# A change to a kernel

A Trainium2 kernel in Tile. Each change is traced through the code before it is run; then its result is given, and at the end why.

## The inputs

From the reference program:

~~~python
D_MODEL = 2048
BATCH = 1
SEQ = 256
DEPTH = 2
GRID_W = 64
CTX_LEN = 256
MIX_WIDTH = D_MODEL
A_HEAD_DIM = 128
A_WIDTH = D_MODEL // 2
A_HEADS = A_WIDTH // A_HEAD_DIM
B_HEADS = 4
B_VAL_WIDTH = D_MODEL // 2
B_VAL_DIM = B_VAL_WIDTH // B_HEADS
B_KEY_WIDTH = B_VAL_WIDTH // 2
B_KEY_DIM = B_KEY_WIDTH // B_HEADS
GATE_RANK = 16
GLA_GATE_TEMP = 16.0
C_HEAD_DIM = 128
C_HEADS = D_MODEL // (2 * C_HEAD_DIM)
C_VAL_DIM = 2 * C_HEAD_DIM
Q_BLOCK = 128
CHUNK = 32
ROPE_BASE = 10000.0
EPS = 1e-6
N_EVEN = (DEPTH + 1) // 2
N_ODD = DEPTH // 2
EVEN_IN_WIDTH = 4 * A_WIDTH + 2 * B_KEY_WIDTH + B_VAL_WIDTH + 2 * GATE_RANK + MIX_WIDTH
ODD_IN_WIDTH = 4 * MIX_WIDTH
kernel_name = "hybrid_hgrn2_gla_diffattn_dit"
_drawn_inputs = setup_inputs
def setup_inputs(seed: int = 0) -> dict:
    key = jax.random.key(seed)
    ks = jax.random.split(key, 20)
    f32 = jnp.float32
    D = D_MODEL
    def nrm(k, shape, scale):
        return jax.random.normal(k, shape, f32) * scale
    return {
        "x": nrm(ks[0], (BATCH, SEQ, D), 1.0),
        "c": nrm(ks[1], (BATCH, D), 1.0),
        "ctx": nrm(ks[2], (BATCH, CTX_LEN, D), 1.0),
        "c_ctx": nrm(ks[3], (D,), 1.0),
        "norm_gain": 1.0 + nrm(ks[4], (DEPTH, D), 0.02),
        "w_ada": nrm(ks[5], (DEPTH, D, 3 * D), 0.5 * D ** -0.5),
        "b_ada": nrm(ks[6], (DEPTH, 3 * D), 0.02),
        "lb_logits": nrm(ks[7], (DEPTH + 1, A_WIDTH), 0.1),
        "w_in_even": nrm(ks[8], (N_EVEN, D, EVEN_IN_WIDTH), D ** -0.5),
        "w_a2": nrm(ks[9], (N_EVEN, 2, GATE_RANK, B_KEY_WIDTH), GATE_RANK ** -0.5),
        "b_a2": nrm(ks[10], (N_EVEN, 2, B_KEY_WIDTH), 0.1),
        "a_out_gain": 1.0 + nrm(ks[11], (N_EVEN, A_HEAD_DIM), 0.02),
        "b_out_gain": 1.0 + nrm(ks[12], (N_EVEN, B_VAL_DIM), 0.02),
        "w_out_even": nrm(ks[13], (N_EVEN, MIX_WIDTH, D), MIX_WIDTH ** -0.5),
        "w_in_odd": nrm(ks[14], (N_ODD, D, ODD_IN_WIDTH), D ** -0.5),
        "q_norm_gain": 1.0 + nrm(ks[15], (N_ODD, C_HEAD_DIM), 0.02),
        "k_norm_gain": 1.0 + nrm(ks[16], (N_ODD, C_HEAD_DIM), 0.02),
        "lambda_qk": nrm(ks[17], (N_ODD, 4, C_HEAD_DIM), 0.1),
        "c_out_gain": 1.0 + nrm(ks[18], (N_ODD, C_VAL_DIM), 0.02),
        "w_out_odd": nrm(ks[19], (N_ODD, MIX_WIDTH, D), MIX_WIDTH ** -0.5),
    }
def setup_inputs(seed=0):
    import zlib
    import numpy as np
    out = dict(_drawn_inputs(seed))
    spreads = {}
    factors = {'norm_gain': 7.25,
     'lb_logits': 8.0,
     'b_a2': 8.0,
     'a_out_gain': 8.0,
     'b_out_gain': 8.0,
     'q_norm_gain': 8.0,
     'k_norm_gain': 8.0,
     'c_out_gain': 8.0}
    for name, (base, spread) in spreads.items():
        noise = np.random.default_rng([zlib.crc32(name.encode()), seed]).standard_normal(out[name].shape)
        drawn = base * np.exp(spread * noise) if base else spread * noise
        out[name] = __import__('jax').numpy.asarray(drawn.astype(out[name].dtype))
    for name, factor in factors.items():
        out[name] = (out[name] * factor).astype(out[name].dtype)
    return out
~~~

## The kernel

This version passes the check below. Parts that the changes do not touch are left out, as marked.

~~~python
import math
from contextlib import ExitStack, nullcontext
import concourse.bass as bass
import concourse.tile as tile
from concourse import mybir
from concourse._compat import with_exitstack
F32 = mybir.dt.float32
F32R = mybir.dt.float32r
BF16 = mybir.dt.bfloat16
I32 = mybir.dt.int32
AF = mybir.ActivationFunctionType
ALU = mybir.AluOpType
AX = mybir.AxisListType
PSUM = bass.MemoryType.PSUM
P = 128
D = 2048
KT = D // P
T = 512
NL = 256
SUB = 32
EPS = 1e-6
LAM_INIT = 0.8 - 0.6 * math.exp(-0.3 * 1)
ATT_SCALE = 128 ** -0.5
V_GAIN = 0
V_BADA = V_GAIN + 2 * KT
V_LB = V_BADA + 2 * 48
V_BA2 = V_LB + 24
V_AG = V_BA2 + 8
V_BG = V_AG + 1
V_QG = V_BG + 2
V_KG = V_QG + 1
V_LAM = V_KG + 1
V_CG = V_LAM + 4
NV = V_CG + 2
CHUNKS = ((0,), (1,), (2, 3), (4, 5), (6, 7), (8, 9), (10, 11), (12, 13), (14, 15))
WAVE_BUFS = 1
SQ_TAGS = ("wh", "wl", "ar", "wh", "wl", "ar", "wh", "wl")
SQ_ENDS = (3, 7, 11, 13, 14, 15)
ADA_BUFS = 8
DOT_BUFS = 3
FILL = ((), tuple((p, 2) for p in range(6)), (), ((0, 4),), ((2, 6),), ((3, 8),), ((4, 8),), ((5, 8),), ((0, 8),))
GLA_WAITS = (4, 2, 2, 3)
NORM_WAITS = {"k": 2, "q": 3}
ATT_WAITS = (6, 2, 3, 2, 2, 2)
RAW_BUFS = 3
WH_BUFS = 3
WL_BUFS = 3
LNEXP = "natural_log_exp_and_others"
SCR_ODD = 6
U_GATE = 84
Y_GATE = 11
Y_STOP = 16
RATES = (0.3, 1.0, 0.4, 1.2, 1.5)
def view(t, off, *dims):
    return bass.AP(t.tensor, t.offset + off, [tuple(t.ap[0])] + [tuple(d) for d in dims])
@with_exitstack
def dit_two_layers(ctx: ExitStack, tc, xT, cc, crow, vecs, w_as, w_as3, w_ad, w_ab, w_wv, w_wq, w_e, w_zz, w_a2, w_eo, w_o, w_oo,
                   consts, rope, masks, outT):
    nc = tc.nc
    pe, act, dve, pool = nc.tensor, nc.scalar, nc.vector, nc.gpsimd
    cp = ctx.enter_context(tc.tile_pool(name="const", bufs=1))
    hp = ctx.enter_context(tc.tile_pool(name="h", bufs=1))
    rp = ctx.enter_context(tc.tile_pool(name="res", bufs=1))
    wp = ctx.enter_context(tc.tile_pool(name="w", bufs=3))
    accp = ctx.enter_context(tc.tile_pool(name="acc", bufs=4, space=PSUM))
    auxp = ctx.enter_context(tc.tile_pool(name="aux", bufs=4, space=PSUM))
    def acc(name):
        return accp.tile([P, T], F32, tag="acc", name=name)
    def aux(name):
        return auxp.tile([P, T], F32, tag="aux", name=name)
    sc = cp.tile([P, KT, 2], F32, name="sc")
    nc.sync.dma_start(sc, cc)
    vec = cp.tile([P, NV], F32, name="vec")
    nc.sync.dma_start(vec, vecs)
    cst = cp.tile([P, 258], F32, name="cst")
    nc.sync.dma_start(cst, consts)
    ident = cst[:, 0:128]
    ones = cst[:, 128:256]
    sel = cst[:, 256:258]
    msk = cp.tile([P, 160], I32, name="msk")
    ones_r = cp.tile([P, P], F32R, name="ones_r")
    act.copy(ones_r, ones)
    epsc = cp.tile([P, 1], F32, name="epsc")
    pool.memset(epsc, EPS)
    mod = cp.tile([P, 2, 48, 2], F32, name="mod")
    gs = cp.tile([P, 2, KT, 2], F32, name="gs")
    part = cp.tile([P, 64, 2, 2], F32, name="part")
    rstd = cp.tile([P, T], F32, name="rstd")
    pace, lows = [None], [None]
    def split(src, dst_hi, dst_lo, eng=None):
        act.copy(dst_hi, src)
        r = (eng or dve).tensor_sub(dst_lo, src, dst_hi.bitcast(F32))
        lows[0] = r.ins
        if eng is None:
            pace[0] = r.ins
    def sum_squares(ps, srcs, width, sqs, hi, lo, wait=2):
        for i, (src, sq) in enumerate(zip(srcs, sqs)):
            act.activation(sq, src, AF.Square)
            if i:
                dve.tensor_tensor(sqs[0], sqs[0], sq, ALU.add)
        act.copy(hi.bitcast(F32R), sqs[0])
        dve.scalar_tensor_tensor(lo.bitcast(F32R), sqs[0], EPS * len(srcs), hi, ALU.add, ALU.subtract)
        yield wait
        pe.matmul(ps[:, :width], ones_r, hi.bitcast(F32R), start=True, stop=False)
        pe.matmul(ps[:, :width], ones_r, lo.bitcast(F32R), start=False, stop=True)
    def load(src, name):
        raw = wp.tile([P, 1024], F32, tag="raw", name=name, bufs=RAW_BUFS)
        n = src.shape[-1]
        nc.sync.dma_start(raw[:, :n], src)
        return raw[:, :n]
    def load_split(src, name, eng=None, raw=None):
        raw = load(src, "raw" + name) if raw is None else raw
        n = raw.shape[-1]
        wh = wp.tile([P, 1024], F32R, tag="wh", name="wh" + name, bufs=WH_BUFS)[:, :n]
        wl = wp.tile([P, 1024], F32R, tag="wl", name="wl" + name, bufs=WL_BUFS)[:, :n]
        split(raw, wh, wl, eng)
        return wh, wl
    live = []
    def tick(n=1):
        for _ in range(n):
            for t in list(live):
                t[1] -= 1
                if t[1] == 0:
                    live.remove(t)
                    start(t[0])
    def start(g):
        n = next(g, "end")
        if n != "end":
            live.append([g, n or 2])
    def flush():
        while live:
            tick()
    def gains(layer, k0, n):
        g = gs[:, layer, k0:k0 + n, :]
        dve.tensor_scalar(g, mod[:, layer, KT + k0:KT + k0 + n, :], 1.0, None, ALU.add)
        dve.tensor_tensor(g, g, view(vec, V_GAIN + layer * KT + k0, (1, n), (0, 2)), ALU.mult)
    def bada(layer, f0, n, ncond):
        return view(vec, V_BADA + layer * 48 + f0, (1, n), (0, ncond))
    table = {"set": None, "last": None}
    def fn(name, out, in_, func, **kw):
        if table["last"] is None:
            r = act.activation(out, in_, func, **kw)
        elif name == LNEXP and table["set"] != LNEXP:
            with tc.issue_after(table["last"]):
                pre = act.preload_act_table_set(LNEXP)
            with tc.issue_after(pre.ins):
                r = act.activation(out, in_, func, **kw)
        else:
            with tc.issue_after(table["last"]):
                r = act.activation(out, in_, func, **kw)
        table["last"], table["set"] = r.ins, name
    def refine(r, ss_ps, n, width, t):
        dve.scalar_tensor_tensor(t[:, :width], ss_ps[:, :width], -0.5 / n, r[:, :width], ALU.mult, ALU.mult)
        dve.tensor_tensor(t[:, :width], t[:, :width], r[:, :width], ALU.mult)
        dve.scalar_tensor_tensor(r[:, :width], t[:, :width], 1.5, r[:, :width], ALU.add, ALU.mult)
    def rstd_from(ss_ps, n, width, name, scr, tag="scr", bufs=3, eps=None):
        r = scr.tile([P, T], F32, tag=tag, name=name, bufs=bufs)
        fn(LNEXP, r[:, :width], ss_ps[:, :width], AF.Ln, scale=1.0 / n, bias=0.0 if eps is None else eps)
        fn(LNEXP, r[:, :width], r[:, :width], AF.Exp, scale=-0.5)
        return r
    hb, hh, hl, xt = [None] * KT, [None] * KT, [None] * KT, [None] * KT
    segs = (slice(0, NL), slice(NL, T))
    def new_h(layer, k):
        hb[k] = hp.tile([P, 2, T], F32R, tag=f"h{k}", name=f"h{layer}_{k}")
        hh[k], hl[k] = hb[k][:, 0, :], hb[k][:, 1, :]
    def make_h(layer, k, c, t, rstd):
        seg, shift = segs[c], mod[:, layer, k, c:c + 1]
        dve.scalar_tensor_tensor(t, xt[k][:, seg], gs[:, layer, k, c:c + 1], rstd[:, seg], ALU.mult, ALU.mult)
        made[0] = act.activation(hh[k][:, seg], t, AF.Identity, bias=shift).ins
        dve.scalar_tensor_tensor(hl[k][:, seg], t, shift, hh[k][:, seg].bitcast(F32), ALU.add, ALU.subtract)
    made, partial = [None], {}
    def proj(units, c0, width, name, h_hi=None, h_lo=None, part=None, k1=KT, eng=None, early=None, raw=None):
        a, b = h_hi or hh, h_lo or hl
        sofar, k0 = partial.get(part, (None, 0))
        ps = (acc if k1 == KT else aux)(name)
        for half in range(2):
            ks, ke = max(k0, 8 * half), min(k1, 8 * half + 8)
# ... lines 178 to 183 left out
            for k in range(ks, ke):
# ... lines 185 to 188 left out
                pe.matmul(ps[:, :width], w2, x1, start=False, stop=(k == k1 - 1))
                if k1 == KT and width == T and k == (ks + ke) // 2 - 1:
                    tick()
            if k1 == KT:
                tick()
        if k1 < KT:
            home = rp if part < 2 or k0 else early
            new = sofar if sofar is not None and part < 2 else home.tile(
                [P, T], F32, tag=f"r{8 + part}", name=f"part{part}_{k1}")
            partial[part] = (new, k1)
        if sofar is not None:
            out = new if k1 < KT else sofar
            dve.tensor_tensor(out, ps, sofar, ALU.add)
# ... lines 202 to 205 left out
    def proj_lat(units, name, hb2):
        ps = acc(name)
        both = ps.rearrange("p (a b) -> p a b", a=2)
        for half in range(2):
# ... lines 210 to 216 left out
            if half:
                pe.matmul(both, w1, hb2[k], start=False, stop=True)
            tick()
        return ps[:, :NL], ps[:, NL:T]
    def v_mms(pss, wh, wl, ks, ts=range(4)):
        for t in ts:
            for kk, k in enumerate(ks):
                w1, w2 = wh[:, kk * T:(kk + 1) * T], wl[:, kk * T:(kk + 1) * T]
                x1, x2 = hh[k][:, t * P:(t + 1) * P], hl[k][:, t * P:(t + 1) * P]
                pe.matmul(pss[t], x1, w1, start=(k == 0), stop=False)
                pe.matmul(pss[t], x1, w2, start=False, stop=False)
                r = pe.matmul(pss[t], x2, w1, start=False, stop=(k == KT - 1))
        return r.ins
    def vgroup(units, name):
        pss = [acc(f"{name}_{t}") for t in range(4)]
        for u in range(8):
            wh, wl = load_split(units[u], f"{name}_{u}")
            for ts in ((0, 1), (2, 3)):
                v_mms(pss, wh, wl, (2 * u, 2 * u + 1), ts)
                tick()
        return pss
    with tc.tile_pool(name="startup", bufs=1) as sp:
        c32 = sp.tile([P, KT, 32], F32, name="c32")
        pool.memset(c32, 0.0)
        fn("silu", c32[:, :, 0:2], sc, AF.Silu)
        b1g = sp.tile([P, KT], F32, name="b1g")
        dve.tensor_scalar(b1g, vec[:, V_BADA + KT:V_BADA + 2 * KT], 1.0, None, ALU.add)
        dve.tensor_tensor(b1g, b1g, vec[:, V_GAIN:V_GAIN + KT], ALU.mult)
        sb0 = sp.tile([P, 2, D], F32, name="sb0")
        def spread(c):
            for j in range(4):
                ps = (aux if j == 3 else acc)(f"sb0_{c}_{j}")
                for i in range(4):
                    pe.matmul(ps[:, i * P:(i + 1) * P], view(c32, (4 * j + i) * 32 + c, (0, P)), ident,
                                  start=True, stop=True)
                dve.tensor_copy(sb0[:, c, j * T:(j + 1) * T], ps)
        for c in range(2):
            spread(c)
        ada = {}
        queue, done = [None], dict(FILL[1])
        def fetch(dst, src):
            with tc.issue_after(queue[0]) if queue[0] is not None else nullcontext():
                queue[0] = nc.sync.dma_start(dst, src).ins
        def loads(ch, u0, u1):
            if ch > last:
                return
            n = len(on_pe(ch)) * P
            ad, ap = ada.setdefault(ch, ([], []))
            for part in ("ap", "ad") if ch == 2 else ("ad", "ap"):
                for h in range(2 if part == "ad" and u0 and len(CHUNKS[ch]) > 1 else 0):
                    ad.append(sp.tile([P, 1024], F32, tag="ar", name=f"ad{ch}_{h}", bufs=DOT_BUFS))
                    fetch(ad[h], w_ad[ch - 2, h])
                for u in range(u0, u1 if part == "ap" else u0):
                    ap.append(sp.tile([P, 768], F32, tag="ap", name=f"ap{ch}_{u}", bufs=ADA_BUFS)[:, :2 * n])
                    fetch(ap[u], (w_as if ch < 2 else w_as3)[8 * (ch if ch < 2 else ch - 2) + u])
        def dots(ch):
            if len(CHUNKS[ch]) == 1:
                return None
            pd = sp.tile([P, 2, 2], F32, tag="pd", name=f"pd{ch}", bufs=2)
            for h, raw in enumerate(ada[ch][0]):
                junk = sp.tile([P, 1024], BF16, tag="scr", name=f"aj{ch}_{h}", bufs=3)
                for c, dst in ((0, junk), (1, raw)):
                    dve.scalar_tensor_tensor(dst, raw, 1.0, sb0[:, c, h * 1024:(h + 1) * 1024], ALU.mult, ALU.mult,
                                             accum_out=pd[:, h, c:c + 1])
            return pd
        def on_pe(ch):
            return [(f, k) for f in (1, 0) for k in CHUNKS[ch]][:3]
        def rows(ch, mx, u0, u1):
            n = len(on_pe(ch)) * P
            for u in range(u0, u1):
                raw = ada[ch][1][u]
                for i in range(2):
                    k = u * 2 + i
                    g = 32 * (k % 4)
                    r = pe.matmul(mx[g:g + 32, :n], c32[:, k, :], raw[:, i * n:(i + 1) * n],
                                  start=(k < 4), stop=(k >= 12), tile_position=(0, g))
            return r.ins
        def mods(ch, mx, pd):
            tiles = on_pe(ch)
            n = len(tiles)
            rs = sp.tile([P, T], F32, tag="rs", name=f"rs{ch}")
            with tc.issue_after(squares[13]) if ch == 0 else nullcontext():
                act.copy(rs[:, :n * P], mx[:, :n * P])
            with tc.issue_after(sums[3]) if ch == 0 else nullcontext():
                for i in range(n):
                    pe.transpose(mx[:, i * P:(i + 1) * P], rs[:, i * P:(i + 1) * P], ident)
            m4 = sp.tile([P, 4, 2], F32, tag="m4", name=f"m4_{ch}")
            dve.tensor_reduce(m4[:, :n, :], view(mx, 0, (128, n), (1, 2), (32, 4)), AX.X, ALU.add)
            for i, (f, k) in enumerate(tiles):
                src = m4[:, i, :]
                if f == 0:
                    dve.tensor_scalar(mod[:, 0, k, :], src, vec[:, V_BADA + k:V_BADA + k + 1], None, ALU.add)
                else:
                    dve.tensor_scalar(gs[:, 0, k, :], src, vec[:, V_GAIN + k:V_GAIN + k + 1], b1g[:, k:k + 1],
                                      ALU.mult, ALU.add)
            if pd is not None:
                k = CHUNKS[ch][1]
                dve.scalar_tensor_tensor(mod[:, 0, k, :], pd[:, 0, :], vec[:, V_BADA + k:V_BADA + k + 1], pd[:, 1, :],
                                         ALU.add, ALU.add)
        def normed(ch):
            for k in CHUNKS[ch]:
                dve.tensor_tensor(xt[k], xt[k], rstd, ALU.mult)
        def make_h0(ch):
            for k in CHUNKS[ch]:
                new_h(0, k)
                if ch < 2:
                    for c in range(2):
                        make_h(0, k, c, sp.tile([P, T], F32, tag="scr", name=f"ht0_{k}_{c}", bufs=3)[:, :NL], rstd)
                    continue
                t = sp.tile([P, T], F32, tag="scr", name=f"ht0_{k}", bufs=3)
                for c in range(2):
                    act.activation(t[:, segs[c]], xt[k][:, segs[c]], AF.Identity, bias=mod[:, 0, k, c:c + 1],
                                   scale=gs[:, 0, k, c:c + 1])
                made[0] = act.copy(hh[k], t).ins
                dve.tensor_sub(hl[k], t, hh[k].bitcast(F32))
        def wave_load(ch):
            k0, nk = CHUNKS[ch][0], len(CHUNKS[ch])
            raws = []
            for what, src, n in (("wv", w_wv, T), ("wq", w_wq, 256)):
                raws.append(wp.tile([P, 1024], F32, tag="raw", name=f"raw{what}{ch}", bufs=RAW_BUFS)[:, :nk * n])
                fetch(raws[-1], src[k0 // 2][:, (k0 % 2) * n:(k0 % 2 + nk) * n])
            return raws
        def fill_load(ch, p, k1):
            k0 = done.get(p, 0)
            done[p] = k1
            raw = wp.tile([P, 1024], F32, tag="raw", name=f"rawfill{ch}", bufs=RAW_BUFS)[:, :(k1 - k0) * P]
            fetch(raw, w_e[U_GATE + 2 * p][:, k0 * P:k1 * P])
            return raw
        def wave_split(ch, raws):
            out = []
            for what, n, raw in zip(("wv", "wq"), (T, 256), raws):
                wh, wl = [sp.tile([P, 2 * n], F32R, tag=f"{what}{x}", name=f"{what}{x}{ch}",
                                  bufs=WAVE_BUFS)[:, :raw.shape[-1]] for x in "hl"]
                split(raw, wh, wl, dve)
                out.append((wh, wl))
            return out
        def wave_q(ch, w2h, w2l):
            for i in range(2):
                for kk, k in enumerate(CHUNKS[ch]):
                    o = kk * 256 + i * P
                    w1, w2 = w2h[:, o:o + P], w2l[:, o:o + P]
                    pe.matmul(wq[i], w1, hh[k], start=(k == 0), stop=False)
                    pe.matmul(wq[i], w1, hl[k], start=False, stop=False)
                    pe.matmul(wq[i], w2, hh[k], start=False, stop=(k == KT - 1))
        last = len(CHUNKS) - 1
        ss0 = aux("ss0")
        for k in range(KT):
            t = rp.tile([P, T], F32, tag=f"r{(k + 8) % KT}", name=f"x0_{k}")
            fetch(t, xT[k])
            xt[k] = t
            if k == 7:
                loads(0, 0, 8)
        raws = wave_load(0)
        loads(1, 0, 4)
        loads(1, 4, 8)
        early = [sp.tile([P, 1024], F32, tag="ar", name=f"early{i}", bufs=DOT_BUFS) for i in range(2)]
        early = [early[i // 4][:, i % 4 * 256:(i % 4 + 1) * 256] for i in range(len(FILL[1]))]
        for (p, _), raw in zip(FILL[1], early):
            fetch(raw, w_e[U_GATE + 2 * p][:, :256])
        squares, sums, group = [], [], []
        for k in range(KT):
            if k % 2 == 0:
                sq = (sp if k // 2 in (2, 5) else wp).tile([P, 2, T], F32, tag=SQ_TAGS[k // 2], name=f"sq0_{k}", bufs=3)
            group.append(sq[:, k % 2, :])
            with tc.issue_after(squares[-1]) if k else nullcontext():
                squares.append(act.activation(group[-1], xt[k], AF.Square).ins)
            if len(group) > 1:
                dve.tensor_tensor(group[0], group[0], group[-1], ALU.add)
            if k in SQ_ENDS:
                sums.append(pe.matmul(ss0, ones, group[0], start=(k == 3), stop=(k == KT - 1)).ins)
                group = []
            if k == 7:
                mx = aux("mx0")
                rows(0, mx, 0, 8)
        nc.sync.dma_start(msk, masks)
        fn(LNEXP, rstd, ss0, AF.Ln, scale=1.0 / D, bias=epsc)
        fn(LNEXP, rstd, rstd, AF.Exp, scale=-0.5)
        with tc.issue_after(table["last"]):
            wn = wave_split(0, raws)
        wv = [acc(f"wv{t}") for t in range(4)]
        wq = [aux(f"wq{t}") for t in range(2)]
        pd = None
        for ch in range(last + 1):
            if ch:
                wvw, wqw = wn
                mx = aux(f"mx{ch}")
                with tc.issue_after(lows[0]):
                    pd = dots(ch)
                with tc.issue_after(sums[-1]) if ch == 1 else nullcontext():
                    r = rows(ch, mx, 0, 4)
                fills = early if ch == 1 else [fill_load(ch, p, k1) for p, k1 in FILL[ch]]
                loads(ch + 1, 0, 4)
                raws = wave_load(ch)
                with tc.issue_after(r):
                    r = v_mms(wv, *wvw, CHUNKS[ch - 1])
                with tc.issue_after(r):
                    r = rows(ch, mx, 4, 8)
                loads(ch + 1, 4, 8)
            mods(ch, mx, pd)
            make_h0(ch)
            if ch == 0:
                first_h = made[0]
            else:
                with tc.issue_after(made[0]):
                    wn = wave_split(ch, raws)
            if 0 < ch < last:
                normed(ch + 1)
            if ch:
                with tc.issue_after(r):
                    wave_q(ch - 1, *wqw)
            for i, (p, k1) in enumerate(FILL[ch]):
                with tc.issue_after(first_h) if ch == 1 else nullcontext():
                    proj(w_e[U_GATE + 2 * p:U_GATE + 2 * p + 2], 0, T, f"fill{p}_{k1}", part=p, k1=k1, early=sp,
                         raw=fills[i])
        wvw, wqw = wn
        v_mms(wv, *wvw, CHUNKS[last])
        wave_q(last, *wqw)
    with tc.tile_pool(name="evenlong", bufs=1) as lp:
        def load_cond(half):
            sb = lp.tile([P, 2, 1024], F32, tag="sb", name=f"sb{half}")
            for c in range(2):
                o = c * D + half * 1024
                nc.sync.dma_start(sb[:, c, :], crow[:, o:o + 1024].broadcast_to([P, 1024]))
            for c in range(2):
                fn("silu", sb[:, c, :], sb[:, c, :], AF.Silu)
            return sb
        def ada_dot(pool_, src, name, sb, outs, bufs):
            raw = pool_.tile([P, 1024], F32, tag="ar", name=f"ar{name}", bufs=bufs)
            nc.sync.dma_start(raw, src)
            for i, (c, o) in enumerate(outs):
                if i + 1 < len(outs):
                    dst = lp.tile([P, 1024], BF16, tag="aj", name=f"aj{name}")
                else:
                    dst = raw
                with tc.issue_after(pace[0]) if pool_ is lp else nullcontext():
                    dve.scalar_tensor_tensor(dst, raw, 1.0, sb[:, c, :], ALU.mult, ALU.mult, accum_out=o)
        with tc.tile_pool(name="even", bufs=1) as ep:
            smask = ep.tile([P, 1056], BF16, name="smask")
            pool.memset(smask, 1.0)
            pool.memset(view(smask, 0, (33, 32)), 0.0)
            gmask = ep.tile([P, 40], F32, name="gmask")
            pool.memset(gmask, 1.0)
            pool.memset(view(gmask, 0, (5, 8)), 0.0)
            Dz = ep.tile([P, 4, SUB], F32, name="Dz")
            pool.memset(Dz, 0.0)
            def finish_part(layer, f0, p0, conds):
                c0, nco = conds[0], len(conds)
                o = mod[:, layer, f0:f0 + 16, c0:c0 + nco]
                dve.tensor_tensor(o, part[:, p0:p0 + 16, 0, c0:c0 + nco], part[:, p0:p0 + 16, 1, c0:c0 + nco], ALU.add)
                dve.tensor_tensor(o, o, bada(layer, f0, 16, nco), ALU.add)
            def bg_ada():
                for h in range(2):
                    sb = load_cond(h)
                    for i in range(64):
                        conds = (1,) if i >= 48 else (0, 1)
                        ada_dot(lp, w_ab[h, i], f"b{h}_{i}", sb, [(c, part[:, i, h, c:c + 1]) for c in conds], 5)
                        if h == 1 and i == 15:
                            finish_part(0, 32, 0, (0, 1))
                        if h == 1 and i == 31:
                            finish_part(1, 0, 16, (0, 1))
                        if h == 1 and i == 47:
                            finish_part(1, 16, 32, (0, 1))
                            gains(1, 0, KT)
                        if h == 1 and i == 63:
                            finish_part(1, 32, 48, (1,))
                        yield
            rate = [0.0]
            def bg_rated():
                due = 0.0
                g = bg_ada()
                while True:
                    due += rate[0]
                    while due >= 1.0:
                        due -= 1.0
                        if next(g, "end") == "end":
                            return
                    yield
            start(bg_rated())
            lb = ep.tile([P, 8], F32, name="lb")
            olb = ep.tile([P, 8], F32, name="olb")
            nolb = ep.tile([P, 8], F32, name="nolb")
            lbt = ep.tile([P, 24], F32, name="lbt")
            lg = vec[:, V_LB:V_LB + 24]
            dve.tensor_tensor(lb, lg[:, 0:8], lg[:, 8:16], ALU.max)
            dve.tensor_tensor(lb, lb, lg[:, 16:24], ALU.max)
            dve.tensor_tensor(view(lbt, 0, (8, 3), (1, 8)), view(vec, V_LB, (8, 3), (1, 8)),
                              view(lb, 0, (0, 3), (1, 8)), ALU.subtract)
            fn(LNEXP, lbt, lbt, AF.Exp)
# ... lines 505 to 513 left out
            def new_lap(nm):
                lap = ep.tile([P, 2, 16, 33], F32, tag="lap", name=f"lap{nm}")
                pool.memset(view(lap, 0, (33, 32)), 0.0)
                return lap
            def decays(nm, lap, escale):
                lf = lap.rearrange("p a b c -> p (a b c)")
                dve.tensor_tensor_scan(lf, smask, lf, 0.0, ALU.mult, ALU.add)
                Pt = ep.tile([P, 40], F32, tag="Pt", name=f"Pt{nm}")
# ... lines 522 to 524 left out
                X = ep.tile([P, 200], F32, tag="X", name=f"X{nm}", bufs=2)
# ... lines 526 to 530 left out
            def factors(nm, lap, escale):
                EP = ep.tile([P, 2, T], F32, tag="EP", name=f"EP{nm}")
                EN = ep.tile([P, 2, T], F32, tag="EN", name=f"EN{nm}")
                cum = view(lap, 1, (527, 2), (33, 16), (1, 32))
                fn(LNEXP, EN.rearrange("p a (b c) -> p a b c", c=32), cum, AF.Exp, scale=-escale)
                fn(LNEXP, EP.rearrange("p a (b c) -> p a b c", c=32), cum, AF.Exp, scale=escale)
                return EP, EN
            def keys(qk, EP, EN, X):
                dve.tensor_tensor(EN[:, 0, :], EN[:, 0, :], qk[:, 0, :], ALU.mult)
                dve.tensor_tensor(EP[:, 1, :], EP[:, 1, :], qk[:, 2, :], ALU.mult)
                pool.tensor_tensor(view(qk, 0, (128, 3), (32, 4), (1, 32)), view(EN, 0, (128, 3), (32, 4), (1, 32)),
                                   view(X, 4, (25, 3), (5, 4), (0, 32)), ALU.mult)
                pool.tensor_tensor(view(qk, 2 * T, (128, 4), (32, 4), (1, 32)),
                                   view(EP, T, (128, 4), (32, 4), (1, 32)),
                                   view(X, 100, (25, 4), (1, 4), (0, 32)), ALU.mult)
            def gla(nm, qk, lap, EP, EN, X, vt, vc, dv, gcol, ridx):
                Q = ep.tile([P, 4, 5, P], F32, tag="Q", name=f"Q{nm}")
# ... lines 548 to 559 left out
                Az = ep.tile([P, T], F32, tag="Az", name=f"Az{nm}")
# ... lines 561 to 589 left out
                S2 = ep.tile([P, 2, 256], F32, tag="S2", name=f"S2{nm}")
# ... lines 591 to 623 left out
                Qf = ep.tile([P, 4, 5, P], F32, tag="Q", name=f"sq{nm}").rearrange("p a b c -> p (a b c)")
                ss = aux(f"ss{nm}")
                sqs = [ep.tile([P, T], F32, tag="scr", name=f"sqs{nm}_{h}", bufs=3) for h in range(nh)]
                yield from sum_squares(ss, ops, T, sqs, Qf[:, 0:T], Qf[:, T:2 * T], GLA_WAITS[3])
                rstd = rstd_from(ss, dv, T, f"rstd{nm}", ep)
                for h in range(nh):
                    res[ridx + h] = rp.tile([P, T], F32, tag=f"r{ridx + h}", name=f"o_{ridx + h}")
                    dve.scalar_tensor_tensor(res[ridx + h], ops[h], vec[:, gcol + h:gcol + h + 1], rstd,
                                             ALU.mult, ALU.mult)
            def evac_v(pss, name):
                vt = ep.tile([P, 4, T], F32, tag="vt", name=f"vt{name}")
                for t in range(4):
                    if t % 2:
                        dve.tensor_copy(vt[:, t, :], pss[t])
                    else:
                        act.copy(vt[:, t, :], pss[t])
                return vt
            def a_decay(nm, hd, qk):
                lap = new_lap(nm)
                o1, o2, l1 = olb[:, hd:hd + 1], nolb[:, hd:hd + 1], lb[:, hd:hd + 1]
                fn("ln", view(lap, 1, (528, 2), (33, 16), (1, 32)),
                               view(qk, 0, (2 * T, 2), (32, 16), (1, 32)), AF.Ln, scale=o1, bias=l1)
                fv = view(qk, 0, (2 * T, 2), (1, T))
                dve.tensor_scalar(fv, fv, o2, o1, ALU.mult, ALU.add)
                X = decays(nm, lap, 1.0)
                EP, EN = factors(nm, lap, 1.0)
                keys(qk, EP, EN, X)
                return lap, X, EP, EN
            def a_q(qk, psq):
                fn("sigmoid", qk[:, 1, :], psq, AF.Sigmoid)
                dve.tensor_tensor(qk[:, 1, :], qk[:, 1, :], psq, ALU.mult)
# ... lines 655 to 657 left out
            for hd in range(8):
# ... lines 659 to 665 left out
                if hd == 0:
                    psf, psb = wq
                    qk = ep.tile([P, 3, T], F32, tag="qk", name=f"qk{nm}")
# ... lines 669 to 674 left out
                else:
                    psf = proj(w_e[u:u + 2], 0, T, f"f{nm}")
                    qk = ep.tile([P, 3, T], F32, tag="qk", name=f"qk{nm}")
# ... lines 678 to 686 left out
            for half in range(2):
                raw = load(w_zz[half], f"rzz{half}")
                wh = wp.tile([P, 1024], F32R, tag="wh", name=f"zh{half}", bufs=WH_BUFS)
# ... lines 690 to 699 left out
            zz = rp.tile([P, T], F32, tag="r15", name="zz")
            w2s = rp.tile([P, 4, P], F32, tag="r14", name="w2s")
            nc.sync.dma_start(w2s, w_a2)
            act.copy(zz, psz)
            def gate(m):
                rate[0] = RATES[3] if m < Y_STOP else 0.0
                ps = proj(w_e[U_GATE + 2 * m:U_GATE + 2 * m + 2], 0, T, f"g0_{m}", part=m)
                sg = ep.tile([P, T], F32, tag="scr", name=f"sg0_{m}", bufs=3)
                fn("silu", sg, ps, AF.Silu)
                dve.tensor_tensor(res[m], res[m], sg, ALU.mult)
            for hd in range(4):
# ... lines 711 to 718 left out
                for d in range(2):
# ... lines 720 to 723 left out
                    mn = ep.tile([P, T], F32, tag="scr", name=f"mn{nm}_{d}", bufs=3)
                    ab = ep.tile([P, T], F32, tag="scr", name=f"ab{nm}_{d}", bufs=3)
# ... lines 726 to 732 left out
                X = decays(nm, lap, 1.0 / 16.0)
                psk = proj(w_e[u:u + 2], 0, T, f"k{nm}")
                qk = ep.tile([P, 3, T], F32, tag="qk", name=f"qk{nm}")
                act.copy(qk[:, 0, :], psk)
                dve.tensor_copy(qk[:, 2, :], psk)
                EP, EN = factors(nm, lap, 1.0 / 16.0)
# ... lines 739 to 747 left out
            def place_y(tag, shape, ks):
                t = ep.tile([P] + shape, F32R, tag=tag, name=f"y{tag}")
                for i, k in enumerate(ks):
                    yh[k], yl[k] = t[:, 2 * i, :], t[:, 2 * i + 1, :]
# ... lines 752 to 762 left out
            for k in range(8, KT):
                yb = hp.tile([P, 2, T], F32R, tag=f"h{k}", name=f"y{k}")
# ... lines 765 to 767 left out
            sb7 = hp.tile([P, 2, T], F32, tag="h7", name="ss1")
            ss1 = sb7[:, 0, :]
            def residual(m, ps, c):
                t = xt[m]
                dve.scalar_tensor_tensor(t[:, segs[c]], ps[:, segs[c]], mod[:, 0, 32 + m, c:c + 1], t[:, segs[c]],
                                         ALU.mult, ALU.add)
            for m in range(KT):
                xt[m] = rp.tile([P, T], F32, tag=f"r{m}", name=f"x1_{m}")
# ... lines 776 to 783 left out
                else:
                    sq = ep.tile([P, T], F32, tag="scr", name=f"sq1_{m}", bufs=3)
# ... lines 786 to 807 left out
    with tc.tile_pool(name="odd", bufs=1) as op:
        def make_h1(k, c):
            if c == 0:
                new_h(1, k)
            if c == 0 and k < 4:
                t = early[:, k // 2, segs[k % 2]]
            else:
                t = op.tile([P, T], F32, tag="scr", name=f"ht1_{k}_{c}", bufs=SCR_ODD)[:, :NL]
            make_h(1, k, c, t, rstd)
        early = hp.tile([P, 2, T], F32, tag="h6", name="ht1")
        vps = [acc(f"vo0_{t}") for t in range(4)]
        held = []
# ... lines 820 to 832 left out
        rp_t = op.tile([P, 512], F32, name="ropeT")
        nc.sync.dma_start(rp_t, rope)
        cosT, sinT = rp_t[:, 0:256], rp_t[:, 256:512]
        lam = op.tile([P, 1], F32, name="lam")
        cg = op.tile([P, 2], F32, name="cg")
        lmt = op.tile([P, 2], F32, name="lmt")
# ... lines 839 to 848 left out
        def rope_split(pr, src, s, name, width):
            sw = op.tile([P, 2, NL], F32, tag="sw", name=f"sw{name}{pr}", bufs=2)
            for g in range(4):
                a, b = slice(32 * g, 32 * g + 32), slice(32 * (g ^ 1), 32 * (g ^ 1) + 32)
                sn = sinT[a, :].rearrange("p (a b) -> p a b", a=1).broadcast_to([32, 2, NL])
                dve.tensor_tensor(sw[b], s[a], sn, ALU.mult)
            dve.tensor_tensor(s, s, cs_b, ALU.mult)
            dve.tensor_tensor(s, s, sw, ALU.add)
            b = op.tile([P, 2, 2, width], F32R, tag=name + "b", name=f"{name}b{pr}")
            split(src, b[:, 0], b[:, 1])
            return b[:, 0], b[:, 1]
        def normed(pr, st, name, i, ps, width, gcol):
            key = name + "n"
            if i == 0:
                st[key] = op.tile([P, 2, width], F32, tag=key, name=f"{key}{pr}")
            raw = st[key][:, i, :]
            if width == T:
                act.copy(raw, ps)
            else:
                act.copy(raw, ps[0])
                dve.tensor_tensor(raw, ps[1], raw, ALU.add)
            sq, hi, lo = [op.tile([P, T], F32, tag="scr", name=f"s{x}{name}{pr}_{i}", bufs=SCR_ODD)[:, :width]
                          for x in "qhl"]
            ss = aux(f"ss{name}{pr}_{i}")
            yield from sum_squares(ss, [raw], width, [sq], hi, lo, NORM_WAITS[name])
            r = rstd_from(ss, P, width, f"r{name}{pr}_{i}", op, "scr", SCR_ODD)
            refine(r, ss, P, width, op.tile([P, T], F32, tag="scr", name=f"rt{name}{pr}_{i}", bufs=SCR_ODD))
            dve.scalar_tensor_tensor(raw, raw, vec[:, gcol:gcol + 1], r[:, :width], ALU.mult, ALU.mult)
            if i == 1:
                src = st[key]
                s = src[:, :, NL:T] if name == "k" else src
                st[name] = rope_split(pr, src, s, name, width)
        def attend(pr, st, vh, vl):
            yield ATT_WAITS[0]
            (kh, kl), (qh, ql) = st["k"], st["q"]
            pT = op.tile([P, 2, 4, NL], F32R, tag="pT", name=f"pT{pr}")
            pTh, pTl = pT[:, 0], pT[:, 1]
            pms = []
            for qt in range(2):
                qs = slice(qt * P, (qt + 1) * P)
                pm = op.tile([P, 2, T], F32, tag="pm", name=f"pm{pr}_{qt}", bufs=2)
                pms.append(pm)
                sm = op.tile([P, 4], F32, tag="st", name=f"st{pr}_{qt}", bufs=2)
# ... lines 892 to 905 left out
            for qt in range(2):
# ... lines 907 to 911 left out
                yield ATT_WAITS[3 + qt]
            op_ps = aux(f"oo{pr}")
            for h in range(2):
                o = op_ps[:, h * NL:(h + 1) * NL]
# ... lines 916 to 920 left out
            sq, hi, lo = [op.tile([P, T], F32, tag="scr", name=f"s{x}o{pr}", bufs=SCR_ODD) for x in "qhl"]
            hs = [slice(h * NL, (h + 1) * NL) for h in range(2)]
            ss = aux(f"sso{pr}")
            yield from sum_squares(ss, [op_ps[:, x] for x in hs], NL, [sq[:, x] for x in hs], hi[:, :NL], lo[:, :NL], ATT_WAITS[5])
            r = rstd_from(ss, 256, NL, f"ro{pr}", op, "scr", SCR_ODD)
            for h in range(2):
                m = 2 * pr + h
# ... lines 928 to 933 left out
        for pr in range(8):
            if pr % 2 == 0:
                if pr:
                    vps = vgroup(w_o[u:u + 8], f"vo{pr}")
                    u += 8
                vb = op.tile([P, 2, 4, T], F32R, tag="vb", name=f"vb{pr}")
# ... lines 940 to 943 left out
            for i in range(2):
                ps = proj(w_o[u:u + 2], 0, T, f"k1_{pr}_{i}")
                u += 2
                start(normed(pr, st, "k", i, ps, T, V_KG))
            for i in range(2):
                ps = proj_lat(w_o[u:u + 2], f"q1_{pr}_{i}", hlat)
                u += 2
                start(normed(pr, st, "q", i, ps, NL, V_QG))
            start(attend(pr, st, vh, vl))
        yb = [None] * KT
        def place_y(tag, ks):
            t = op.tile([P, 2, len(ks) * NL], F32R, tag=tag, name=f"z{tag}")
            for i, k in enumerate(ks):
                yb[k] = t[:, :, i * NL:(i + 1) * NL]
        for m in range(KT):
            g1, g2 = proj_lat(w_o[u:u + 2], f"g1_{m}", hlat)
            u += 2
            sg = op.tile([P, T], F32, tag="scr", name=f"sg1_{m}", bufs=SCR_ODD)
# ... lines 962 to 974 left out
        for m in range(KT):
            xl = xt[m][:, NL:T]
            for o in proj_lat(w_oo[2 * m:2 * m + 2], f"o1_{m}", yb):
                dve.scalar_tensor_tensor(xl, o, mod[:, 1, 32 + m, 1:2], xl, ALU.mult, ALU.add)
            nc.scalar.dma_start(outT[m], xl)
def _pack(np, inp):
    f = np.float32
    def mt(w, c0):
        w = w[:, c0:c0 + P].reshape(KT, P, P).transpose(1, 0, 2)
        return [w[:, 0:8].reshape(P, 1024), w[:, 8:16].reshape(P, 1024)]
    def vg(w, c0):
        w = w[:, c0:c0 + T].reshape(KT, P, T).transpose(1, 0, 2)
        return [w[:, 2 * u:2 * u + 2].reshape(P, 1024) for u in range(8)]
    xa = np.concatenate([inp["ctx"][0], inp["x"][0]], axis=0)
    xT = xa.T.reshape(KT, P, T)
    cc = np.stack([inp["c_ctx"], inp["c"][0]], axis=-1).reshape(KT, P, 2).transpose(1, 0, 2)
    cols = lambda a: a.reshape(-1, P).T
    vecs = np.concatenate([
        cols(inp["norm_gain"]), cols(inp["b_ada"]), cols(inp["lb_logits"]), cols(inp["b_a2"][0]),
        cols(inp["a_out_gain"]), cols(inp["b_out_gain"]), cols(inp["q_norm_gain"]), cols(inp["k_norm_gain"]),
        cols(inp["lambda_qk"][0]), cols(inp["c_out_gain"])], axis=1)
    crow = np.concatenate([inp["c_ctx"], inp["c"][0]])[None, :]
    def ft(l, f):
        w = inp["w_ada"][l][:, f * P:(f + 1) * P].T
        return [w[:, 0:1024], w[:, 1024:2048]]
    def shifts(tiles):
        w = np.concatenate([inp["w_ada"][0][:, t * P:(t + 1) * P] for t in tiles], axis=1)
        n = w.shape[1]
        return w.reshape(8, 2, P, n).transpose(0, 2, 1, 3).reshape(8, P, 2 * n)
    w_as = np.concatenate([shifts([KT + k, k]) for k, in CHUNKS[:2]])
    w_as3 = np.concatenate([shifts([KT + k, KT + k + 1, k]) for k, _ in CHUNKS[2:]])
    w_ad = np.stack([np.stack(ft(0, k)) for _, k in CHUNKS[2:]])
    order = [(0, 32 + i) for i in range(16)] + [(1, i) for i in range(48)]
    w_ab = np.stack([np.stack([ft(l, t)[h] for l, t in order]) for h in range(2)])
    we = inp["w_in_even"][0]
    w_wv = np.stack(vg(we, 3072))
    wq = np.concatenate([we[:, b:b + P] for b in (1024, 2048)], axis=1)
    w_wq = wq.reshape(8, 2, P, 256).transpose(0, 2, 1, 3).reshape(8, P, 512)
    units = []
    for g in range(2):
# ... lines 1015 to 1024 left out
    for m in range(KT):
        units += mt(we, 6176 + m * P)
    w_e = np.stack(units)
    z = np.zeros((D, P), f)
    z[:, 0:16] = we[:, 6144:6160]
    z[:, 32:48] = we[:, 6144:6160]
    z[:, 64:80] = we[:, 6160:6176]
    z[:, 96:112] = we[:, 6160:6176]
    w_zz = np.stack(mt(z, 0))
    w_a2 = np.zeros((P, 4, P), f)
    for d in range(2):
        for r in (64 * d, 64 * d + 32):
            w_a2[r:r + 16] = inp["w_a2"][0, d].reshape(16, 4, P)
    w_eo = np.stack([x for m in range(KT) for x in mt(inp["w_out_even"][0], m * P)])
    wo = inp["w_in_odd"][0]
    units = []
# ... lines 1041 to 1047 left out
    for m in range(KT):
        units += mt(wo, 6144 + m * P)
    w_o = np.stack(units)
    w_oo = np.stack([x for m in range(KT) for x in mt(inp["w_out_odd"][0], m * P)])
    pos = np.arange(NL)
    pos_r, pos_c = (pos // 64).astype(f), (pos % 64).astype(f)
# ... lines 1054 to 1066 left out
    masks = np.zeros((P, 160), np.int32)
    masks[:, 0:128] = ~((s // SUB == t // SUB) & (s > t))
    masks[:, 128:160] = (s % SUB) >= np.arange(SUB)[None, :]
    return dict(xT=xT, cc=cc, crow=crow, vecs=vecs, w_as=w_as, w_as3=w_as3, w_ad=w_ad, w_ab=w_ab, w_wv=w_wv, w_wq=w_wq, w_e=w_e, w_zz=w_zz,
                w_a2=w_a2, w_eo=w_eo, w_o=w_o, w_oo=w_oo, consts=consts, rope=rope, masks=masks)
def kernel(**inputs):
    import numpy as np
    import concourse.bacc as bacc
    from concourse.bass_utils import run_bass_kernel_spmd
    nc = bacc.Bacc("TRN2", target_bir_lowering=False, num_devices=1, dynamic_dma_scratch_size=1024)
    packed = _pack(np, {k: np.asarray(v) for k, v in inputs.items()})
    arrays, args = {}, []
    for name, a in packed.items():
        a = np.ascontiguousarray(a)
        arrays[f"in_{name}"] = a
        args.append(nc.dram_tensor(f"in_{name}", a.shape, mybir.dt.from_np(a.dtype), kind="ExternalInput").ap())
    args.append(nc.dram_tensor("out_T", (KT, P, NL), F32, kind="ExternalOutput").ap())
    with tile.TileContext(nc) as tc:
        dit_two_layers(tc, *args)
    r = run_bass_kernel_spmd(nc, [arrays], core_ids=[0])
    o = np.asarray(r.results[0]["out_T"])
    return np.ascontiguousarray(o.reshape(D, NL).T).reshape(1, NL, D)
~~~

## The check

Each version is built for the chip and then run in the instruction-level simulator with its race detector on. The run must end, and the outputs must be finite and agree with the reference within bounds. A version can fail by a data race, a semaphore race, a deadlock, NaN or inf, wrong values, a read of memory that it has not written, or a refusal by the build. The simulator fills memory that was never written with NaN and refuses most reads of bytes that still belong to an earlier tile. Tile gives a tile its slot at its first write; tiles of one tag take their slots in the order in which the code first writes them, while other ready work may be reordered; a deadlock over slots is found when the kernel is built.

## Change 1, to the kernel above

~~~diff
--- before.py
+++ after.py
@@ -36,8 +36,8 @@
 WAVE_BUFS = 1
 SQ_TAGS = ("wh", "wl", "ar", "wh", "wl", "ar", "wh", "wl")
 SQ_ENDS = (3, 7, 11, 13, 14, 15)
-ADA_BUFS = 8
-DOT_BUFS = 3
+ADA_BUFS = 9
+EARLY_BUFS = 4
 FILL = ((), tuple((p, 2) for p in range(6)), (), ((0, 4),), ((2, 6),), ((3, 8),), ((4, 8),), ((5, 8),), ((0, 8),))
 GLA_WAITS = (4, 2, 2, 3)
 NORM_WAITS = {"k": 2, "q": 3}
@@ -54,7 +54,7 @@
 def view(t, off, *dims):
     return bass.AP(t.tensor, t.offset + off, [tuple(t.ap[0])] + [tuple(d) for d in dims])
 @with_exitstack
-def dit_two_layers(ctx: ExitStack, tc, xT, cc, crow, vecs, w_as, w_as3, w_ad, w_ab, w_wv, w_wq, w_e, w_zz, w_a2, w_eo, w_o, w_oo,
+def dit_two_layers(ctx: ExitStack, tc, xT, cc, crow, vecs, w_as, w_as4, w_ab, w_wv, w_wq, w_e, w_zz, w_a2, w_eo, w_o, w_oo,
                    consts, rope, masks, outT):
     nc = tc.nc
     pe, act, dve, pool = nc.tensor, nc.scalar, nc.vector, nc.gpsimd
@@ -242,16 +242,6 @@
         b1g = sp.tile([P, KT], F32, name="b1g")
         dve.tensor_scalar(b1g, vec[:, V_BADA + KT:V_BADA + 2 * KT], 1.0, None, ALU.add)
         dve.tensor_tensor(b1g, b1g, vec[:, V_GAIN:V_GAIN + KT], ALU.mult)
-        sb0 = sp.tile([P, 2, D], F32, name="sb0")
-        def spread(c):
-            for j in range(4):
-                ps = (aux if j == 3 else acc)(f"sb0_{c}_{j}")
-                for i in range(4):
-                    pe.matmul(ps[:, i * P:(i + 1) * P], view(c32, (4 * j + i) * 32 + c, (0, P)), ident,
-                                  start=True, stop=True)
-                dve.tensor_copy(sb0[:, c, j * T:(j + 1) * T], ps)
-        for c in range(2):
-            spread(c)
         ada = {}
         queue, done = [None], dict(FILL[1])
         def fetch(dst, src):
@@ -261,37 +251,23 @@
             if ch > last:
                 return
             n = len(on_pe(ch)) * P
-            ad, ap = ada.setdefault(ch, ([], []))
-            for part in ("ap", "ad") if ch == 2 else ("ad", "ap"):
-                for h in range(2 if part == "ad" and u0 and len(CHUNKS[ch]) > 1 else 0):
-                    ad.append(sp.tile([P, 1024], F32, tag="ar", name=f"ad{ch}_{h}", bufs=DOT_BUFS))
-                    fetch(ad[h], w_ad[ch - 2, h])
-                for u in range(u0, u1 if part == "ap" else u0):
-                    ap.append(sp.tile([P, 768], F32, tag="ap", name=f"ap{ch}_{u}", bufs=ADA_BUFS)[:, :2 * n])
-                    fetch(ap[u], (w_as if ch < 2 else w_as3)[8 * (ch if ch < 2 else ch - 2) + u])
-        def dots(ch):
-            if len(CHUNKS[ch]) == 1:
-                return None
-            pd = sp.tile([P, 2, 2], F32, tag="pd", name=f"pd{ch}", bufs=2)
-            for h, raw in enumerate(ada[ch][0]):
-                junk = sp.tile([P, 1024], BF16, tag="scr", name=f"aj{ch}_{h}", bufs=3)
-                for c, dst in ((0, junk), (1, raw)):
-                    dve.scalar_tensor_tensor(dst, raw, 1.0, sb0[:, c, h * 1024:(h + 1) * 1024], ALU.mult, ALU.mult,
-                                             accum_out=pd[:, h, c:c + 1])
-            return pd
+            ap = ada.setdefault(ch, [])
+            for u in range(u0, u1):
+                ap.append(sp.tile([P, 1024], F32, tag="ap", name=f"ap{ch}_{u}", bufs=ADA_BUFS)[:, :2 * n])
+                fetch(ap[u], (w_as if ch < 2 else w_as4)[8 * (ch if ch < 2 else ch - 2) + u])
         def on_pe(ch):
-            return [(f, k) for f in (1, 0) for k in CHUNKS[ch]][:3]
+            return [(f, k) for f in (1, 0) for k in CHUNKS[ch]]
         def rows(ch, mx, u0, u1):
             n = len(on_pe(ch)) * P
             for u in range(u0, u1):
-                raw = ada[ch][1][u]
+                raw = ada[ch][u]
                 for i in range(2):
                     k = u * 2 + i
                     g = 32 * (k % 4)
                     r = pe.matmul(mx[g:g + 32, :n], c32[:, k, :], raw[:, i * n:(i + 1) * n],
                                   start=(k < 4), stop=(k >= 12), tile_position=(0, g))
             return r.ins
-        def mods(ch, mx, pd):
+        def mods(ch, mx):
             tiles = on_pe(ch)
             n = len(tiles)
             rs = sp.tile([P, T], F32, tag="rs", name=f"rs{ch}")
@@ -309,10 +285,6 @@
                 else:
                     dve.tensor_scalar(gs[:, 0, k, :], src, vec[:, V_GAIN + k:V_GAIN + k + 1], b1g[:, k:k + 1],
                                       ALU.mult, ALU.add)
-            if pd is not None:
-                k = CHUNKS[ch][1]
-                dve.scalar_tensor_tensor(mod[:, 0, k, :], pd[:, 0, :], vec[:, V_BADA + k:V_BADA + k + 1], pd[:, 1, :],
-                                         ALU.add, ALU.add)
         def normed(ch):
             for k in CHUNKS[ch]:
                 dve.tensor_tensor(xt[k], xt[k], rstd, ALU.mult)
@@ -369,14 +341,14 @@
         raws = wave_load(0)
         loads(1, 0, 4)
         loads(1, 4, 8)
-        early = [sp.tile([P, 1024], F32, tag="ar", name=f"early{i}", bufs=DOT_BUFS) for i in range(2)]
+        early = [sp.tile([P, 1024], F32, tag="ar", name=f"early{i}", bufs=EARLY_BUFS) for i in range(2)]
         early = [early[i // 4][:, i % 4 * 256:(i % 4 + 1) * 256] for i in range(len(FILL[1]))]
         for (p, _), raw in zip(FILL[1], early):
             fetch(raw, w_e[U_GATE + 2 * p][:, :256])
         squares, sums, group = [], [], []
         for k in range(KT):
             if k % 2 == 0:
-                sq = (sp if k // 2 in (2, 5) else wp).tile([P, 2, T], F32, tag=SQ_TAGS[k // 2], name=f"sq0_{k}", bufs=3)
+                sq = (sp if k // 2 in (2, 5) else wp).tile([P, 2, T], F32, tag=SQ_TAGS[k // 2], name=f"sq0_{k}", bufs=EARLY_BUFS if k // 2 in (2, 5) else 3)
             group.append(sq[:, k % 2, :])
             with tc.issue_after(squares[-1]) if k else nullcontext():
                 squares.append(act.activation(group[-1], xt[k], AF.Square).ins)
@@ -395,13 +367,10 @@
             wn = wave_split(0, raws)
         wv = [acc(f"wv{t}") for t in range(4)]
         wq = [aux(f"wq{t}") for t in range(2)]
-        pd = None
         for ch in range(last + 1):
             if ch:
                 wvw, wqw = wn
                 mx = aux(f"mx{ch}")
-                with tc.issue_after(lows[0]):
-                    pd = dots(ch)
                 with tc.issue_after(sums[-1]) if ch == 1 else nullcontext():
                     r = rows(ch, mx, 0, 4)
                 fills = early if ch == 1 else [fill_load(ch, p, k1) for p, k1 in FILL[ch]]
@@ -412,7 +381,7 @@
                 with tc.issue_after(r):
                     r = rows(ch, mx, 4, 8)
                 loads(ch + 1, 4, 8)
-            mods(ch, mx, pd)
+            mods(ch, mx)
             make_h0(ch)
             if ch == 0:
                 first_h = made[0]
@@ -1002,8 +971,7 @@
         n = w.shape[1]
         return w.reshape(8, 2, P, n).transpose(0, 2, 1, 3).reshape(8, P, 2 * n)
     w_as = np.concatenate([shifts([KT + k, k]) for k, in CHUNKS[:2]])
-    w_as3 = np.concatenate([shifts([KT + k, KT + k + 1, k]) for k, _ in CHUNKS[2:]])
-    w_ad = np.stack([np.stack(ft(0, k)) for _, k in CHUNKS[2:]])
+    w_as4 = np.concatenate([shifts([KT + k, KT + k + 1, k, k + 1]) for k, _ in CHUNKS[2:]])
     order = [(0, 32 + i) for i in range(16)] + [(1, i) for i in range(48)]
     w_ab = np.stack([np.stack([ft(l, t)[h] for l, t in order]) for h in range(2)])
     we = inp["w_in_even"][0]
@@ -1067,7 +1035,7 @@
     masks = np.zeros((P, 160), np.int32)
     masks[:, 0:128] = ~((s // SUB == t // SUB) & (s > t))
     masks[:, 128:160] = (s % SUB) >= np.arange(SUB)[None, :]
-    return dict(xT=xT, cc=cc, crow=crow, vecs=vecs, w_as=w_as, w_as3=w_as3, w_ad=w_ad, w_ab=w_ab, w_wv=w_wv, w_wq=w_wq, w_e=w_e, w_zz=w_zz,
+    return dict(xT=xT, cc=cc, crow=crow, vecs=vecs, w_as=w_as, w_as4=w_as4, w_ab=w_ab, w_wv=w_wv, w_wq=w_wq, w_e=w_e, w_zz=w_zz,
                 w_a2=w_a2, w_eo=w_eo, w_o=w_o, w_oo=w_oo, consts=consts, rope=rope, masks=masks)
 def kernel(**inputs):
     import numpy as np
~~~

### Trace

1. The hunks, in order.
 - Constants: `ADA_BUFS` goes 8 to 9; `DOT_BUFS = 3` becomes `EARLY_BUFS = 4`.
 - Signature: `w_as3` and `w_ad` become `w_as4`.
 - Startup: `sb0` and `spread` go, along with their acc and aux tiles.
 - `loads`: one list `ap`, tiles of 1024 fp32; no `ad` tiles in tag `ar`.
 - `dots` goes, with its `pd` and `aj` tiles.
 - `on_pe`: the `[:3]` goes, so n is 512 for pairs.
 - `mods`: the `pd` branch goes.
 - `early` and the `ar` squares use `EARLY_BUFS`.
 - Chunk loop: the `dots` call and its `issue_after(lows[0])` go.
 - `_pack`: `w_as4` has four tiles per chunk; the dict matches.

2. Names and argument order. `kernel` appends arguments in dict order: `xT, cc, crow, vecs, w_as, w_as4, w_ab, w_wv`. The signature has the same sequence. `crow` is still read by `load_cond`, and `ft` by `w_ab`. In the printed lines no use of `sb0`, `dots`, `pd` as a chunk result, `w_ad` or `DOT_BUFS` remains. `lows[0]` is still set in `split`, now unread. `ada_dot` has its own `ar` tag, in pool `lp`.

3. Packing against consumption. For chunk 2, `(2, 3)`, `shifts([KT + 2, KT + 3, 2, 3])` makes w `[2048, 512]`, which becomes `(8, 2, 128, 512)`, then `(8, 128, 1024)`. Unit u, half i holds input rows `(2u+i)*128 + p`. `rows` multiplies it with `c32[:, k, :]` at `k = u*2 + i`, where `cc` has the same k-then-p layout. `on_pe(2)` is `(1,2), (1,3), (0,2), (0,3)`, the packed column order. Unit index is `8 * (ch - 2) + u`: 0 for ch 2, 24 for ch 5 u 0, 55 for ch 8 u 7; the array has 7*8 = 56. Chunks 0 and 1 still use `w_as` with n = 256 and a 512-wide slice.

4. Does the wider matmul fit a bank? The output is `mx[g:g+32, :512]`, 2048 bytes, exactly one PSUM bank of fp32, and the moving operand is 512 columns: both at the limits the Trainium skill states for matmuls. Starts: k = 0..3 hit g = 0, 32, 64, 96 with `start=(k < 4)`, and `first_mm` clears only the bank in the quadrants written, so the four quadrant groups do not clear one another. The wider columns all receive k, k+4, k+8, k+12. All 32 stationary columns exist because `c32` is memset before silu writes columns 0 and 1, so every one of the 128 partitions of `mx` is written.

5. `mods` with n = 4. `rs` is `[P, T]`; `rs[:, :512]` fills it from `mx`. Four transposes write `mx` columns 0..511, after the copy that reads them, a dependency Tile tracks. Could the fourth transpose harm the earlier three? A start clears bits, not data, and nothing accumulates there afterwards. `m4` is `[P, 4, 2]`, so `m4[:, :4, :]` fits. The reduce view `(128, 4), (1, 2), (32, 4)` reads at most 384 + 1 + 96 = 481 of 512 and sums the four quadrants. i = 0, 1 write `gs` for 2 and 3; i = 2, 3 write `mod[:, 0, 2]` and `mod[:, 0, 3]` with `vec[:, V_BADA + k]`. The second shift was formerly pd0 + b + pd1, the same sum over 2048 inputs; now it comes in fp32 from the PE. `make_h0` reads `mod` after `mods`, with both k written.

6. Space, per partition. Removed: `sb0` 2*2048*4 = 16384, plus two `pd` of 16 bytes each before padding. Added: `ap` from 8*3072 = 24576 to 9*4096 = 36864, that is 12288; `ar` from 3*4096 to 4*4096, that is 4096. The additions total 16384, equal to `sb0`; `pd` makes the net slightly negative. `aj` was 1024 bf16 = 2048 bytes in `scr`, whose fp32 tiles are also 2048, so that tag keeps its size. The startup pool does not grow.

7. Tag `ar`: can slots deadlock? The users are now `early0`, `early1`, `sq0_4`, `sq0_10`: four tiles, four slots, so none waits for a release. The `bufs` argument is 4 at both sites, since `k // 2 in (2, 5)` is exactly where `SQ_TAGS` says `"ar"`; the `wp` squares keep 3. `sq0_4` follows the early tiles in first-write order, and their fetch follows `ap1_7`. With nine slots `ap1_7` waits for `ap0_6`, read by `rows(0, mx, 0, 8)`. Does that wait on `sq0_4`? `rows` reads only `c32` and `ap0`, and its tile `mx0` comes in tag order after the first write of `ss0`, the sum at k = 3; the sum at k = 7 is other ready-or-not work with no dependency into `rows`, and no `issue_after` ties them. With eight slots `ap1_7` waited for `ap0_7`, so the new wait ends earlier.

8. Tag `ap` over the loop. Tile j of chunk ch+1 takes the slot of j-1 of ch, and tile 0 that of tile 7 of ch-1. At ch 1, `ap2_0..3` need `ap0_7` and `ap1_0..2`, read by `rows(1, mx, 0, 4)`, which precedes. `ap2_4` needs `ap1_3`, also first half; `ap2_5..7` need `ap1_4..6`, read in the second half. At ch 5 the same. The second half needs `v_mms`, fed by splits from the previous trip, not by fetches queued behind `ap(ch+1)_5`. At ch 8, `loads(9, ...)` returns. No cycle appears.

9. PSUM pools. Without `spread`, aux first writes run `ss0`, `mx0`, `mx1`, `wq0`, `wq1`. The fifth takes the slot of `ss0` or of `mx0`; `ss0` is freed by the Ln into `rstd`, which precedes any h and so precedes `wave_q(0)`. After that `wq` holds two slots, and `mx` and the fills rotate through the other two; `mx` ends at the reduce. `acc` starts empty for the four `wv`.

10. Ordering lost with `dots`: the edge on `lows[0]` only shaped DVE order. `raw` and `junk` had no other readers, so no data wait disappears with them. The proj bodies and some uses are left out.

11. Weighing: no fault was found. The riskiest new access is the 512-column `rows` write into `mx`, closed by `mx` being `[P, T]` with T = 512 and by `m4` already having four rows. Space is balanced to the byte, apart from `pd`. The forecast is a pass.

Verdict before the run: it passes the check (chance of passing: 92 in 100).

### Result

The version passed the check. It also gave the right result on a Trainium2 chip.

## Why change 1 passed

A near version deadlocked:

~~~text
DeadlockException: Deadlock detected!
Tile sq0_4_184 (needed by I-185, InstActivation from kernel.py::354) is waiting for a slot of tag 'ar' of pool 'startup' (bufs=2); all of that tag's slots are held by early0_166, early1_167.
Tile ap2_3_281 (needed by I-282, InstDMACopy from kernel.py::249) is waiting for a slot of tag 'ap' of pool 'startup' (bufs=11); all of that tag's slots are held by ap1_0_150, ap1_1_152, ap1_2_154, ap1_3_156, ap1_4_158, ap1_5_160, ap1_6_162, ap1_7_164, ap2_0_275, ap2_1_277, ap2_2_279.
Tile w2s_4123 (needed by I-4124, InstDMACopy from kernel.py::671) is waiting for a slot of tag 'r14' of pool 'res' (bufs=1); all of that tag's slots are held by x0_6_110.
[cut]
~~~

From that version to this one:

~~~diff
--- before.py
+++ after.py
@@ -37,6 +37,6 @@
 SQ_TAGS = ("wh", "wl", "ar", "wh", "wl", "ar", "wh", "wl")
 SQ_ENDS = (3, 7, 11, 13, 14, 15)
-ADA_BUFS = 11
-EARLY_BUFS = 2
+ADA_BUFS = 9
+EARLY_BUFS = 4
 FILL = ((), tuple((p, 2) for p in range(6)), (), ((0, 4),), ((2, 6),), ((3, 8),), ((4, 8),), ((5, 8),), ((0, 8),))
 GLA_WAITS = (4, 2, 2, 3)
~~~

The weakest place is tag `ar` of pool `startup`. `early0` and `early1` are fetched before the squares and are read only by the chunk 1 fills, through `raw=fills[i]`. Those fills come under `tc.issue_after(first_h)`. The first h needs `rstd`, which needs `ss0`, the sum over all the squares. So both early slots stay taken until every square has been summed.

`sq0_4`, a square, uses the same tag and is first written after them. With `EARLY_BUFS = 2` the message shows it waiting while `early0` and `early1` hold every slot. The ring closes: square, sum, `rstd`, h, fill, release of the early tiles, square.

The passing line is `EARLY_BUFS = 4`: `early0`, `early1`, `sq0_4` and `sq0_10` get a slot each. The kernel before the change had three, which let `sq0_10` follow `sq0_4`.

The wait of `ap2_3` on eleven `ap` tiles is likely a consequence: it needs `ap1_0`, read by `rows(1, mx, 0, 4)` under `tc.issue_after(sums[-1])`. The wait of `w2s` on `x0_6` is likely another. The deciding rule, slots given at first write in code order, is the stated rule of Tile; the code and message show it at work. Three slots in the new version: not run.

The trace in hindsight. The forecast was right. Step 7 decided it: four users of `ar`, four slots, and `sq0_4` after the early tiles in first-write order. It did not spell out that the early tiles are held until after all the squares, which is what makes fewer than three slots fatal. Recounted: the additions of 12288 and 4096 equal the 16384 bytes of `sb0`; the last unit is 55 of 56; the reduce reaches 481; with nine slots `ap1_7` follows `ap0_6`. Step 2's claim about remaining uses and step 10 rest partly on left-out lines; the passing run settles that no missing name is met and that the `ap` and aux rotations do not deadlock. The chip result confirms the values.

To carry over. When a change resizes a tag shared by tiles loaded early and scratch written later, count the slots against the tiles whose last reader depends on that scratch: there must be at least one more slot than such tiles.
